# A change to a kernel

A Trainium2 kernel in raw Bass. Each change is traced through the code before it is run; then its result is given, and at the end why.

## The inputs

From the reference program:

~~~python
D_MODEL = 1024
BATCH = 1
SEQ = 1024
DEPTH = 1
DEC_BATCH = 8
DEC_SEQ = 1
PAST_LEN = 8192
PAGE_SIZE = 128
N_META = 16
MIX_WIDTH = D_MODEL
CONV_CH = MIX_WIDTH // 2
CONV_WIDTH = 3
RET_HEADS = 4
QK_DIM = (MIX_WIDTH // 2) // RET_HEADS
V_DIM = (MIX_WIDTH // 2) // RET_HEADS
RET_WIDTH = RET_HEADS * V_DIM
CHUNK = 128
D_FF = 4 * D_MODEL
ROPE_BASE = 10000.0
EPS = 1e-6
IN_WIDTHS = (CONV_CH, CONV_CH, CONV_CH, RET_HEADS * QK_DIM, RET_HEADS * QK_DIM, RET_WIDTH, RET_WIDTH)
IN_TOTAL = sum(IN_WIDTHS)
SPLITS = tuple(int(s) for s in np.cumsum(IN_WIDTHS)[:-1])
kernel_name = "hymba_conv_retention_decode_step"
_drawn_inputs = setup_inputs
def setup_inputs(seed: int = 0) -> dict:
    key = jax.random.key(seed)
    ks = jax.random.split(key, 16)
    f32 = jnp.float32
    return {
        "x_prompt": jax.random.normal(ks[0], (BATCH, SEQ, D_MODEL), f32),
        "x_sample": jax.random.normal(ks[1], (DEC_BATCH, DEC_SEQ, D_MODEL), f32),
        "cache_conv": jax.random.normal(ks[2], (DEPTH, DEC_BATCH, CONV_WIDTH - 1, CONV_CH), f32),
        "state_ret": 0.5 * jax.random.normal(ks[3], (DEPTH, DEC_BATCH, RET_HEADS, QK_DIM, V_DIM), f32),
        "meta_tokens": jax.random.normal(ks[4], (N_META, D_MODEL), f32),
        "norm_mix": 1.0 + 0.02 * jax.random.normal(ks[5], (DEPTH, D_MODEL), f32),
        "w_in": jax.random.normal(ks[6], (DEPTH, D_MODEL, IN_TOTAL), f32) * D_MODEL ** -0.5,
        "conv_w": jax.random.normal(ks[7], (DEPTH, CONV_WIDTH, CONV_CH), f32) * CONV_WIDTH ** -0.5,
        "w_out": jax.random.normal(ks[8], (DEPTH, MIX_WIDTH, D_MODEL), f32) * MIX_WIDTH ** -0.5,
        "norm_mlp": 1.0 + 0.02 * jax.random.normal(ks[9], (DEPTH, D_MODEL), f32),
        "w_up": jax.random.normal(ks[10], (DEPTH, D_MODEL, D_FF), f32) * D_MODEL ** -0.5,
        "w_down": jax.random.normal(ks[11], (DEPTH, D_FF, D_MODEL), f32) * D_FF ** -0.5,
        "norm_final": 1.0 + 0.02 * jax.random.normal(ks[12], (D_MODEL,), f32),
    }
def setup_inputs(seed=0):
    import zlib
    import numpy as np
    out = dict(_drawn_inputs(seed))
    spreads = {}
    factors = {'norm_mlp': 3.573, 'norm_final': 2.859}
    for name, (base, spread) in spreads.items():
        noise = np.random.default_rng([zlib.crc32(name.encode()), seed]).standard_normal(out[name].shape)
        drawn = base * np.exp(spread * noise) if base else spread * noise
        out[name] = __import__('jax').numpy.asarray(drawn.astype(out[name].dtype))
    for name, factor in factors.items():
        out[name] = (out[name] * factor).astype(out[name].dtype)
    return out
~~~

## The kernel

This version passes the check below. Parts that the changes do not touch are left out, as marked.

~~~python
from contextlib import ExitStack
import concourse.bass as bass
import numpy as np
from concourse import mybir
from concourse.alu_op_type import AluOpType as ALU
F32 = mybir.dt.float32
F32R = mybir.dt.float32r
ACT = mybir.ActivationFunctionType
P = 128
D = 1024
META = 16
SEQ = 1024
SAMPLES = 8
PAST = 8192
HEADS = 4
DFF = 4 * D
EPS = 1e-6
DK = 128
KT = D // P
PROMPT = META + SEQ
COLS = PROMPT + SAMPLES
XT = -(-COLS // P)
LAST = COLS - (XT - 1) * P
TAIL = PROMPT - (XT - 1) * P
NT = 3
TW = (COLS - META) // NT
START = [META + TW * t for t in range(NT)]
INUNITS = 6
CH = D // 2
SCALE = float(DK) ** -0.5
U0, C0, B0, Q0, K0, V0, G0 = (4 * i for i in range(7))
GMIX, GMLP, CW, CACHE = 0, KT, 2 * KT, 2 * KT + 12
PROWS = CACHE + SAMPLES * 2 * 4
GAM, GAMP, GAMT, KDEC, KDECT = range(5)
G_IN = XT
G_HEAD = INUNITS * NT
G_OUT = G_IN + HEADS * G_HEAD
U_IN = KT
U_OUT = U_IN + HEADS * INUNITS
LOADS_OUT = [1 + 2 * HEADS] * 3 + [1]
HALF = (COLS - META) // 2
TQ = HALF // 2
SEQ_OUT = [(n, l) for n in range(KT) for l in ((0, 1) if n < 4 else (1, 0))]
GROUPS = len(SEQ_OUT)
TILE_OUT = [(n, t) for n in range(KT) for t in ((0, 1, 2) if n < 4 else (2, 1, 0))]
TILES = len(TILE_OUT)
A_OP = ((0, 0), 1, (0, 1), 2, 0, (1, 1), 3)
BANK = (0, 1, 0, 1, 2, 1, 2)
STARTS = (True, True, False, False, True, False, False)
UNITS = DFF // P // 2
LASTU = UNITS - 1
BLOCKS = 8
DN = [(b, n, (0, 1)) for b in range(BLOCKS) for n in range(4 if b < BLOCKS - 1 else 1)] + [(BLOCKS - 1, n, (t,)) for t in range(2) for n in range(1, 4)]
ND = len(DN)
NW = 4 * BLOCKS
FINAL_AT = {(NW, 4): 0, (NW, 6): 1, (NW + 1, 3): 2, (NW + 1, 6): 3, (NW + 2, 2): 4}
NORM_AT = {(NW, 6): (0, 0), (NW + 1, 0): (0, 1), (NW + 1, 2): (1, 0), (NW + 1, 3): (1, 1), (NW + 1, 6): (2, 0), (NW + 2, 0): (2, 1),
           (NW + 2, 2): (3, 0), (NW + 2, 3): (3, 1), (NW + 2, 5): (4, 2)}
EARLY_AT = (NW + 2, 5)
def dn_slot(wi):
    return wi - NW + 4 if wi >= NW - 2 else 1 if wi > 4 and wi % 2 else 0
ACC = [[(4, 1), (5, 1), (6, 1), (7, 1)], [(0, 1), (7, 0), (1, 1), (2, 1)], [(0, 0), (3, 1), (1, 0), (2, 0)], [(3, 0), (4, 0), (5, 0), (6, 0)]]
OF_STEP = (None, 1, 0, 3, 3, 2, 1)
FIRST_AT = (2, 3, 4, 6)
def cols(half):
    c0 = META + HALF * half
    return c0, c0 + HALF
MID_HIGH = ({11: 0, 13: 1, 15: 2, 17: 3, 20: 4, 21: 5, 22: 6}, {4: 0, 6: 1, 8: 2, 12: 3, 15: 4, 19: 5, 22: 6})
MID_LOW = ({12: 0, 15: 1, 17: 2, 19: 3, 22: 4, 24: 5, 26: 6}, {6: 0, 9: 1, 12: 2, 16: 3, 19: 4, 23: 5, 26: 6})
def wide(t, first=0):
    return (first, START[0] + TW) if t == 0 else (START[t], START[t] + TW)
CONV0 = META - 2
def unit_cols(n, t):
    return wide(t) if n < 1 else narrow(t) if n < 2 else wide(t, CONV0) if n < 4 else narrow(t)
def narrow(t):
    return START[t], START[t] + TW
WARM = (7, 3)
AHEAD = {}
# ... lines 79 to 81 left out
EDGE = (0, 2 * P + 4, HALF)
FINAL = [(l, c, c + P) for l in range(2) for c in (0, P)] + [(None, 2 * P, EDGE[1]), (0, EDGE[1], 388), (1, EDGE[1], 388), (1, 388, HALF), (0, 388, HALF)]
REST, FIRST_LATE = 4, 5
EARLY_F, LATE_F = (0, 1, 2, 4, 5, 6), (3, 7)
Y_FREE = {4: 1, 5: 1, 6: 1, 7: 1, 8: 3}
def dn_cols(ts):
    return (0, HALF) if len(ts) == 2 else (EDGE[ts[0]], EDGE[ts[0] + 1])
def final_count(i):
    return i + 1 + (i >= FIRST_LATE)
def chunk_step(half):
    return half - 15 if 15 <= half <= 15 + XT else None
def tok(i):
    return P * i, min(P * i + P, COLS)
def program(nc, io):
    ctx = ExitStack()
    with ctx:
        place = [16512]
        def at(name, shape, dt, offset):
            return nc.alloc_sbuf_tensor_at(name, [P, *shape], dt, offset=offset)
        def region(size):
            here = place[0]
            place[0] = here + -(-size // 32) * 32
            assert place[0] <= 229344, place[0]
            return here
        def sem(name):
            return ctx.enter_context(nc.semaphore(name))
        W4 = 4 * COLS
        a = region(2 * KT * W4)
        x_hi = at("x_hi", [KT, COLS], F32R, a)
        x_lo = at("x_lo", [KT, COLS], F32R, a + KT * W4)
# ... lines 112 to 126 left out
        OP = 4 * 4 * HALF
# ... lines 128 to 136 left out
        x_raw = at("x_raw", [3, D], F32, t)
# ... lines 138 to 152 left out
        S = at("S", [P], F32, region(512))
# ... lines 154 to 157 left out
        ident = at("ident", [P], F32, ident_at)
# ... lines 159 to 168 left out
        O_END = o + 4 * OP
        S_LAST = z0 + 4 * OP
        S_NEXT = S_LAST + 4 * 2 * HALF
        assert S_NEXT + 4 * HALF <= ident_at
        OP_HI = (z0, a + 2 * OP, a, y, z0 + 2 * OP, y + 2 * OP, o)
        OP_LO = (z0 + OP, a + 3 * OP, a + OP, y + OP, z0 + 3 * OP, y + 3 * OP, o + OP)
# ... lines 175 to 182 left out
        SLOT = [w2 + 4096 * i for i in range(4)] + [o2 + 4096 * i for i in range(3)]
# ... lines 184 to 194 left out
        def mid_place(par, j, lo):
            at_q = 7 * par + j
            return (OP_LO if lo else OP_HI)[at_q // 2] + OP // 2 * (at_q % 2)
# ... lines 198 to 200 left out
        SECOND = [w, w + 2048, w + 4096, w + 6144, w2 + 14336, o2 + OP, region(2048)]
        FREE = [mid_place(0, j, lo) for j in range(7) for lo in range(2)]
        def dn_place(n, i):
            if n == 0:
                return SLOT[i // 2] + 2048 * (i % 2)
            if n == 1:
                return SECOND[i]
            return FREE[(7 * (n - 2) + i) // 2] + 2048 * ((7 * (n - 2) + i) % 2)
# ... lines 209 to 215 left out
        def hid_half(n, l):
            return hid[:, n, META + HALF * l:META + HALF * l + HALF]
        def gain_at(n):
            return prm[:, GMLP + n:GMLP + n + 1]
        def acc(n, which):
            row, half = ACC[n][which]
            return hid[:, row, META + HALF * half:META + HALF * half + HALF]
        h_dram = nc.dram_tensor("h_dram", (P, KT, COLS - META), F32, kind="Internal").ap()
        s_dram = nc.dram_tensor("s_dram", (COLS - META,), F32, kind="Internal").ap()
        rx_dram = nc.dram_tensor("rx_dram", (XT * P,), F32, kind="Internal").ap()
        r_dram = nc.dram_tensor("r_dram", (COLS - META,), F32, kind="Internal").ap()
        m_dram = nc.dram_tensor("m_dram", (UNITS, P, 7, HALF), F32, kind="Internal").ap()
        pair = [ctx.enter_context(nc.psum_tensor(f"pair{i}", [P, 2, 512], F32)) for i in range(4)]
        bank = [pair[i // 2][:, i % 2, :] for i in range(8)]
        MAIN = bank[0:3]
        O_B, SC_B, KT_B, S_B, SMP_B = bank[3:8]
        XT_B = [(bank[3], bank[4]), (bank[5], bank[6])]
        x_in, x_half, wv_first = [sem(f"x_in{i}") for i in range(3)], sem("x_half"), sem("wv_first")
        raw_in = [sem(f"raw_in{i}") for i in range(4)]
        ident_in, mix_in, prm_in, tab_in = sem("ident_in"), sem("mix_in"), sem("prm_in"), sem("tab_in")
        vs_out, state_in, vbc_in, gain_in = sem("vs_out"), sem("state_in"), sem("vbc_in"), sem("gain_in")
        state_out, S_out, conv_out = sem("state_out"), sem("S_out"), sem("conv_out")
        y_stored = [sem(f"y_stored{i}") for i in range(4)]
        const_set, prm_t, prm_ready = sem("const_set"), sem("prm_t"), sem("prm_ready")
        xT_done, xhi_done, xlo_done = sem("xT_done"), sem("xhi_done"), sem("xlo_done")
# ... lines 241 to 272 left out
        def stores(passes, parity):
            return 16 * ((passes + 1 - parity) // 2)
        def wait_alone(engine, semaphore, value):
            engine.wait_ge(semaphore, value)
            engine.sem_inc(passed, 1)
        w_in_t = io["w_in"][0].rearrange("(k p) n -> p k n", p=P)
# ... lines 279 to 282 left out
        IN_TILES = [K0, Q0, U0, C0, G0, B0]
        K_ORDER = [k for k in range(KT) if k != HEADS - 1] + [HEADS - 1]
        def raw_loaded_in(h, n):
            return 16 * (2 + n // 3) + 32 * h
        def half_bank(i):
            return bank[BANK[i]]
        def tiles_of(gi):
            return 3 * (gi // 2) + 2 + gi % 2
        def final_bank(i):
            return pair[(3, 2, 3, 2, 3, 2, 1, 0, 3)[i]]
        def final_rows(i):
            l, c0, c1 = FINAL[i]
            return (c1 - c0) * (2 if l is None else 1)
        def unit(slot, ktiles):
            return w_raw[:, slot, :].rearrange("p (k n) -> p k n", k=ktiles)
        block = ctx.enter_context(nc.Block())
        @block.sync
        def _(sp):
            def load_x(i):
                if i >= 3:
                    sp.wait_ge(xlo_done, 2 * (i - 2))
                    sp.wait_ge(ssqx_done, i - 2)
                s = i % 3
                if i == 0:
                    sp.dma_start(x_raw[META:P, s, 0:CH], xp[0:P - META, 0:CH]).then_inc(x_half, 16)
                    sp.dma_start(ident[:, :], io["ident"]).then_inc(ident_in, 16)
                    sp.dma_start(unit(0, 2)[:, 0:1, :], w_in_t[:, 0:1, V0 * P:(V0 + 4) * P]).then_inc(wv_first, 16)
                    sp.dma_start(x_raw[META:P, s, CH:D], xp[0:P - META, CH:D]).then_inc(x_in[s], 16)
                    sp.dma_start(unit(0, 2)[:, 1:2, :], w_in_t[:, 1:2, V0 * P:(V0 + 4) * P]).then_inc(raw_in[0], 16)
                elif i == XT - 1:
                    sp.dma_start(x_raw[0:TAIL, s, :], xp[SEQ - TAIL:SEQ, :]).then_inc(x_in[s], 16)
                    sp.dma_start(x_raw[TAIL:LAST, s, :], xs.rearrange("b s d -> (b s) d")).then_inc(x_in[s], 16)
                else:
                    sp.dma_start(x_raw[:, s, :], xp[P * i - META:P * i - META + P, :]).then_inc(x_in[s], 16)
            load_x(0)
            def load_v(u):
                sp.dma_start(unit(u, 2), w_in_t[:, 2 * u:2 * u + 2, V0 * P:(V0 + 4) * P]).then_inc(raw_in[u], 16)
            load_v(1)
            load_v(2)
# ... lines 322 to 335 left out
            with sp.Fori(0, HEADS) as h:
                for n in range(INUNITS):
                    wait_alone(sp, w_ready, INUNITS * h + (U_IN + n - 2))
                    sp.dma_start(unit(n % 3, KT), w_in_t[:, :, bass.ds(h * P + IN_TILES[n] * P, P)]).then_inc(raw_in[n % 3], 16)
                    if n == 3:
                        wait_alone(sp, y_ready, 3 * h + 3)
# ... lines 342 to 345 left out
            def load_out(n):
                sp.wait_ge(w_ready, U_OUT + n - 1)
                sp.dma_start(unit(n % 2, KT), w_out_t[:, :, P * n:P * n + P]).then_inc(raw_in[n % 2], 16)
            def load_up(u):
                for i in range(2):
                    c0 = P * (u + UNITS * i)
                    sp.dma_start(up_raw[u % 2][:, i, :, :], w_up_t[:, :, c0:c0 + P]).then_inc(up_in[u % 2], 16)
            def save_h(n):
                sp.wait_ge(h_done, 3 * n + 3)
                sp.dma_start(h_dram[:, n, :], hid[:, n, META:COLS]).then_inc(h_saved[n], 16)
# ... lines 356 to 376 left out
            def store_row(q, j):
                which = (0, 6, 2).index(j)
                sp.wait_ge(mid_set, 4 * q + which + 1)
                sp.dma_start(m_dram[q, :, j, :], hid_half(j, 0)).then_inc((first_saved, c22_saved, c21_saved)[which][q % 2], 16)
            def store_sums(q):
                sp.wait_ge(mid_sums, 4 * q + 4)
                sp.dma_start(m_dram[q, :, 3:6, :], hid[:, 3:6, META:META + HALF]).then_inc(rest_saved[q % 2], 16)
                sp.dma_start(m_dram[q, :, 1, :], hid_half(1, 0)).then_inc(rest_saved[q % 2], 16)
            def load_down(wi):
                b, n = wi // 4, wi % 4
                for i in range(2):
                    for j in range(2):
                        c0 = P * (n + 4 * i)
                        sp.dma_start(dn_raw[wi % 2][:, 2 * i + j, :, :], w_down_t[:, 16 * j + 2 * b:16 * j + 2 * b + 2, c0:c0 + P]).then_inc(dn_in[wi % 2], 16)
# ... lines 391 to 406 left out
            def load_h(n, i):
                which = (1, 0, 3, 2)[i]
                f, l = n + 4 * (which // 2), which % 2
                if n:
                    sp.wait_ge(dn_read, 7 * (n - 1) + FIRST_AT[i])
                sp.dma_start(h_in[:, i, :], h_dram[:, f, HALF * l:HALF * l + HALF]).then_inc(h_back[i], 16)
# ... lines 413 to 441 left out
            def load_mids(wi):
                b, n = wi // 4, wi % 4
                if b < BLOCKS - 1:
                    for j in ((2,), (3, 4), (5, 6), ())[n] if b == 0 else ((0, 1, 2), (3, 4), (5, 6), ())[n]:
                        load_mid(7 * (b + 1) + j)
# ... lines 447 to 484 left out
        def _(pool):
            g = nc.gpsimd
            def gain(slot, loaded, gtile, ktiles=KT, k0=0):
                pool.wait_ge(raw_in[slot], loaded)
                wt = unit(slot, ktiles)
                gb = prm[:, gtile + k0:gtile + k0 + ktiles].unsqueeze(2).to_broadcast([P, ktiles, 1024 // ktiles])
                g.tensor_tensor(wt, wt, gb, ALU.mult).then_inc(w_gained, 1)
# ... lines 492 to 534 left out
            def residual(n):
                g.tensor_tensor(hid[:, n, META:COLS], x_hi[:, n, META:COLS], x_lo[:, n, META:COLS], ALU.add).then_inc(xs_done, 1)
            def up_sum(u, i):
# ... lines 538 to 552 left out
                elif i == 1:
                    pool.wait_ge(up_sums, 4 * u + 1)
                    g.tensor_tensor(sums[1][:, :], sums[0][:, :], a11, ALU.subtract).then_inc(up_sums, 1)
                elif i == 2:
                    g.tensor_tensor(sums[2][:, :], a21, a11, ALU.subtract).then_inc(up_sums, 1)
                else:
                    pool.wait_ge(up_sums, 4 * u + 2)
                    g.tensor_tensor(sums[3][:, :], a12, sums[1][:, :], ALU.subtract).then_inc(up_sums, 1)
            pool.wait_ge(main_done, G_OUT)
            pool.wait_ge(ylo_done, 6)
# ... lines 563 to 573 left out
            def down_sum(wi):
# ... lines 575 to 583 left out
                pool.wait_ge(dn_sums, 4 * wi + 1)
                g.tensor_tensor(dn_s[1][:, :, :], dn_s[0][:, :, :], a11, ALU.subtract).then_inc(dn_sums, 1)
                g.tensor_tensor(dn_s[2][:, :, :], a11, a21, ALU.subtract).then_inc(dn_sums, 1)
                pool.wait_ge(dn_sums, 4 * wi + 2)
                g.tensor_tensor(dn_s[3][:, :, :], a12, dn_s[1][:, :, :], ALU.subtract).then_inc(dn_sums, 1)
            def down_low(wi, i):
                n = dn_slot(wi)
                src = dn_raw[wi % 2][:, 2 * A_OP[i][0] + A_OP[i][1], :, :] if i in (0, 2, 5) else dn_s[A_OP[i]][:, :, :]
                pool.wait_ge(dn_high, 7 * wi + i + 1)
                g.tensor_tensor(dn_lo[n][i][:, :, :], src, dn_hi[n][i][:, :, :], ALU.subtract).then_inc(dn_ready, 1)
            for wi in range(NW):
                down_sum(wi)
                for i in range(7):
                    down_low(wi, i)
            def close(q):
                b, n, ts = DN[q]
                c0, c1 = dn_cols(ts)
                for which, seen in ((2, 1), (1, 2), (3, 5)):
                    pool.wait_ge(dn_read, 7 * q + (seen if q >= NW else 7))
                    c = acc(n, which)[:, c0:c1]
                    g.tensor_tensor(c, c, a1[:, n, c0:c1], ALU.add).then_inc(closed, 1)
            def gather(n):
                for which in range(4):
                    l = which % 2
                    g.tensor_copy(rest_f[:, n + 4 * (which // 2), 4 * l:4 * l + 4], acc(n, which)[:, 2 * P:EDGE[1]]).then_inc(gathered, 1)
# ... lines 609 to 615 left out
        def _(act):
            s = nc.scalar
            def high(slot, dst_slot, used, dst=w_hi):
                if used is not None:
                    act.wait_ge(main_done, used)
                s.activation(dst[:, dst_slot, :], w_raw[:, slot, :], ACT.Copy).then_inc(w_high, 1)
            act.dma_start(x_raw[0:META, 0, :], meta).then_inc(x_half, 16)
            act.dma_start(prm_raw[GMIX:GMIX + KT, :], io["norm_mix"].rearrange("l (k p) -> (l k) p", p=P)).then_inc(mix_in, 16)
            act.sem_inc(state_out, 16)
            act.sem_inc(S_out, 16)
            def x_high(i, halves=(0, 1)):
                c0, c1 = tok(i)
                for hf in halves:
                    act.wait_ge(xT_done, 2 * i + hf + 1)
                    src = XT_B[i % 2][hf][:, :].rearrange("p (k c) -> p k c", c=P)[:, :, 0:c1 - c0]
                    if i == XT - 1:
                        s.activation(x_end[:, 4 * hf:4 * hf + 4, 0:LAST], src, ACT.Copy)
                        s.activation(x_end[:, 4 * hf:4 * hf + 4, LAST:32], src[:, :, 0:32 - LAST], ACT.Copy)
                    s.activation(x_hi[:, 4 * hf:4 * hf + 4, c0:c1], src, ACT.Copy).then_inc(xhi_done, 1)
            for i in range(XT):
                rows = tok(i)[1] - tok(i)[0]
                if i > 1:
                    x_high(i)
                if i == 0:
                    x_high(0, (0,))
                    act.wait_ge(prm_t, 1)
                    s.activation(prm[:, 0:KT], SMP_B[:, 0:KT], ACT.Copy).then_inc(prm_ready, 1)
                    act.wait_ge(prm_ready, 1)
                    for k in range(KT):
                        if k == 2:
                            x_high(0, (1,))
                        act.wait_ge(raw_in[k // 2] if k else wv_first, 16)
                        s.activation(wv_hi[:, k, :], unit(k // 2, 2)[:, k % 2, :], ACT.Copy, scale=prm[:, GMIX + k:GMIX + k + 1]).then_inc(w_high, 1)
                    act.wait_ge(prm_t, 2)
                    s.activation(prm[:, KT:PROWS], SMP_B[:, KT:PROWS], ACT.Copy).then_inc(prm_ready, 1)
                    x_high(1)
                if i == 0:
                    act.wait_ge(x_half, 32)
                act.wait_ge(x_in[i % 3], 16 * (i // 3 + 1) + 16 * (i == XT - 1))
                s.activation(q_dec[0:rows, 0:D], x_raw[0:rows, i % 3, :], ACT.Square, accum_out=ssq_x[0:rows, i:i + 1]).then_inc(ssqx_done, 1)
                act.wait_ge(ssqx_done, i + 1)
                if i == 0:
# ... lines 658 to 660 left out
            act.wait_ge(prm_t, 3)
            s.activation(r_rows[0:XT, :], SMP_B[0:XT, 0:P], ACT.Copy).then_inc(prm_ready, 1)
            act.wait_ge(prm_ready, 3)
            act.dma_start(rx_dram.rearrange("(c p) -> c p", p=P), r_rows[0:XT, :]).then_inc(rx_moved, 16)
# ... lines 665 to 685 left out
            def y_high(parts, l):
                c0, c1 = cols(l)
                for k0, k1 in parts:
                    ins = s.activation(y_hi[:, k0:k1, l, :], y_raw[:, k0:k1, c0:c1], ACT.Copy)
                ins.then_inc(yhi_done, 1)
            def head(h, last):
                for n in range(INUNITS):
                    if n + 1 < INUNITS or not last:
                        act.wait_ge(w_gained, INUNITS * h + n + 2)
                    else:
                        act.wait_ge(raw_in[0], 16 * (LOADS_OUT[0] + 1))
                    high((n + 1) % 3 if n + 1 < INUNITS else 0, (n + 1) % 2, G_HEAD * h + (G_IN + NT * n))
                    for t in range(NT):
# ... lines 699 to 701 left out
                        if j == 4:
                            act.wait_ge(rot_added, 6 * h + 3)
                            s.activation(k_smp, k_rot[:, PROMPT:COLS], ACT.Copy, scale=SCALE).then_inc(ksmp_ready, 1)
                            s.activation(v_tail[0:TAIL, :].unsqueeze(1), v[0:TAIL, XT - 1:XT, bass.ds(h * P, P)], ACT.Copy).then_inc(vtail_ready, 1)
                        if j == 5:
                            wait_alone(act, state_in, 16 * h + 16)
# ... lines 708 to 747 left out
            def square(gi):
                n, l = SEQ_OUT[gi]
                act.wait_ge(h_done, tiles_of(gi))
                if gi == 0:
                    act.wait_ge(S_out, 16 * HEADS + 16)
                if gi > 2:
                    act.wait_ge(ssq_done, gi - 2)
                s.activation(ssq_h[:, l, :] if n == 0 else h_sq[:, :], hid_half(n, l), ACT.Square).then_inc(hsq_done, 1)
            def first_block(k):
                if k:
                    act.wait_ge(t1_done, k)
                s.activation(b_one[:, :], hid_half(k, 0), ACT.Copy, scale=gain_at(k)).then_inc(one_done, 1)
# ... lines 760 to 772 left out
            def block_split(i):
                act.wait_ge(t3_done if i == 3 else t4_done, 4)
                act.wait_ge(main_done, G_OUT + TILES)
                n0 = 0 if i == 3 else 4
                s.activation(b_hi[i][:, :, :], hid[:, n0:n0 + 4, META:META + HALF], ACT.Copy).then_inc(op_high[i], 1)
            def std_rows(t):
                act.wait_ge(sum_done, t + 1)
                if t == 1:
                    act.wait_ge(ssq_done, GROUPS - 2)
                s.activation(std_row[t][0:1, :, :], pair[3][0:1, :, 0:TQ], ACT.Sqrt, scale=1.0 / D, bias=eps[0:1, :]).then_inc(std2_done, 1)
            def up_source(u, i):
                if i in (0, 2, 5):
                    r, c = A_OP[i]
                    return up_raw[u % 2][:, r, 4 * c:4 * c + 4, :]
                return (up_s if u else up_s0)[A_OP[i]][:, :].rearrange("p (k n) -> p k n", n=P)
            def up_split(u, i):
                if u:
                    act.wait_ge(up_done, 7 * (u - 1) + i + 1)
                else:
                    act.wait_ge(main_done, G_OUT + TILES - (3 if i < 2 else 0))
                if i in (0, 2, 5):
                    act.wait_ge(up_in[u % 2], 32 * (u // 2 + 1))
                else:
                    act.wait_ge(up_sums, 4 * u + A_OP[i] + 1)
                s.activation(up_hi[i][:, :, :], up_source(u, i), ACT.Copy).then_inc(up_high, 1)
# ... lines 798 to 833 left out
            def mid_split(m):
                b, j = m // 7, m % 7
                act.wait_ge(mid_in[j], 16 * (b + 1))
                for half in range(2):
                    s.activation(m_hi[b % 2][j][:, half, :], m_raw[b % 2][j][:, half, :], ACT.Copy).then_inc(mid_high, 1)
            def squared(q, which):
                act.wait_ge(up_scaled, 4 * q + which + 1)
                x = (hid_half(0, 0), hid_half(6, 0), hid_half(2, 0), hid_half(3, 1))[which]
                s.activation(x, x, ACT.Square).then_inc(mid_set, 1)
            up_split(0, 2)
            SPLITS = {(0, 0): ((0, 3),), (0, 1): ((0, 4),), (0, 2): ((0, 5),), (0, 3): ((0, 6),), (0, 4): ((1, 0),), (0, 5): ((1, 1), (1, 2), (1, 3)),
# ... lines 845 to 887 left out
            for q, (b, n, ts) in enumerate(DN):
                for i in range(7):
                    if b < BLOCKS - 1 and 7 * n + i in MID_HIGH[b > 0]:
                        mid_split(7 * (b + 1) + MID_HIGH[b > 0][7 * n + i])
                    if b == 0 and i == 0:
                        act.wait_ge(dn_done, 7 * q + 1)
                        s.activation(a1[:, n, :].rearrange("p (t c) -> p t c", c=TQ), pair[BANK[0]][:, :, 0:TQ], ACT.Copy).then_inc(a1_copied, 1)
                    if q == 0 and i == 0:
                        mid_split(6)
# ... lines 897 to 919 left out
            END = len(FINAL) - 1
# ... lines 921 to 924 left out
        def _(dve):
            d = nc.vector
            def low(slot, dst_slot, high_count, lo=w_lo, hi=w_hi):
                dve.wait_ge(w_high, high_count)
                d.tensor_tensor(lo[:, dst_slot, :], w_raw[:, slot, :], hi[:, dst_slot, :], ALU.subtract).then_inc(w_ready, 1)
            dve.sem_inc(y_ready, 3)
            d.memset(eps, EPS).then_inc(const_set, 1)
            d.memset(ones[:, :], 1.0).then_inc(const_set, 1)
            d.memset(rstd_x[:, XT - 1:XT], 0.0).then_inc(const_set, 1)
            def read_v(i):
                rows = tok(i)[1] - tok(i)[0]
                dve.wait_ge(rstdx_done, i + 1)
                dve.wait_ge(main_done, i + 1)
                src = MAIN[i % 3][0:rows, :]
                if i == XT - 1:
                    d.tensor_copy(vt[0:rows, :], MAIN[i % 3][32:32 + rows, :]).then_inc(pack_ready, 1)
                    dve.wait_ge(pack_ready, 3)
                    d.tensor_tensor(vt[0:rows, :], src, vt[0:rows, :], ALU.add).then_inc(pack_ready, 1)
                    dve.wait_ge(pack_ready, 4)
                    src = vt[0:rows, :]
                d.tensor_scalar(v[0:rows, i, :], src, rstd_x[0:rows, i:i + 1], None, ALU.mult).then_inc(main_read, 1)
            def row_rms(i):
                rows = tok(i)[1] - tok(i)[0]
                dve.wait_ge(stdx_done, i + 1)
                d.reciprocal(rstd_x[0:rows, i:i + 1], std_x[0:rows, i:i + 1]).then_inc(rstdx_done, 1)
            dve.wait_ge(ident_in, 16)
            def x_low(i, halves=(0, 1)):
                c0, c1 = tok(i)
                for hf in halves:
                    dve.wait_ge(xhi_done, 2 * i + hf + 1)
                    src = XT_B[i % 2][hf][:, :].rearrange("p (k c) -> p k c", c=P)[:, :, 0:c1 - c0]
                    if i == XT - 1:
                        d.tensor_tensor(x_end[:, 4 * hf:4 * hf + 4, 32:32 + LAST], src, x_hi[:, 4 * hf:4 * hf + 4, c0:c1], ALU.subtract).then_inc(pack_ready, 1)
                    d.tensor_tensor(x_lo[:, 4 * hf:4 * hf + 4, c0:c1], src, x_hi[:, 4 * hf:4 * hf + 4, c0:c1], ALU.subtract).then_inc(xlo_done, 1)
            for i in range(XT):
                if i > 1:
                    x_low(i)
                if i == 0:
                    x_low(0, (0,))
                    for k in range(KT):
                        if k == 2:
                            x_low(0, (1,))
                        dve.wait_ge(w_high, k + 1)
                        d.scalar_tensor_tensor(out=wv_lo[:, k, :], in0=unit(k // 2, 2)[:, k % 2, :], scalar=prm[:, GMIX + k:GMIX + k + 1],
                                               in1=wv_hi[:, k, :], op0=ALU.mult, op1=ALU.subtract).then_inc(w_ready, 1)
                    x_low(1)
                if i >= 2:
                    read_v(i - 2)
# ... lines 973 to 979 left out
            OWN = 5
# ... lines 981 to 997 left out
            def y_low(parts, l, count):
                c0, c1 = cols(l)
                dve.wait_ge(yhi_done, count)
                for k0, k1 in parts:
                    d.tensor_tensor(y_lo[:, k0:k1, c0:c1], y_raw[:, k0:k1, c0:c1], y_hi[:, k0:k1, l, :], ALU.subtract).then_inc(ylo_done, 1)
            def head(h, last):
                own = [0]
                def mine(ins):
                    own[0] += 1
                    ins.then_inc(dve_own, 1)
                    dve.wait_ge(dve_own, OWN * h + own[0])
                most, rest = ((0, HEADS - 1), (HEADS, KT)), ((HEADS - 1, HEADS),)
# ... lines 1010 to 1072 left out
                            def cw(r):
                                return prm[:, bass.ds(h + (CW + 4 * r), 1)]
                            def cache(r):
                                rows_ = prm[:, CACHE:PROWS].rearrange("p (b r c) -> p r c b", b=SAMPLES, r=2)
                                return rows_[:, r, bass.ds(h, 1), :]
# ... lines 1078 to 1080 left out
                            def cucols(c0, c1):
                                return cu[:, c0:c1].unsqueeze(1)
# ... lines 1083 to 1096 left out
            def halves(x):
                return x.rearrange("p (t c) -> p t c", c=TQ)
            def out_read(j):
                n, t = TILE_OUT[j]
                dve.wait_ge(main_done, G_OUT + j + 1)
                dve.wait_ge(xs_done, n + 1)
                hc = hid[:, n, START[t]:START[t] + TW]
                d.tensor_tensor(hc, bank[j % 6][:, 0:TW], hc, ALU.add).then_inc(h_done, 1)
            def square_sum(gi):
                l = SEQ_OUT[gi][1]
                dve.wait_ge(hsq_done, gi + 1)
                if gi > 2:
                    dve.wait_ge(ssq_done, gi - 2)
                d.tensor_tensor(ssq_h[:, l, :], ssq_h[:, l, :], h_sq[:, :], ALU.add).then_inc(ssq_done, 1)
# ... lines 1111 to 1132 left out
            def op_rest(i, k):
                n = k + 4 if i in (2, 6) else k
                dve.wait_ge(op_high[i], k + 1)
                src = hid_half(n, 1 if i in (1, 4, 6) else 0)
                if i in (1, 4):
                    if i == 4:
                        dve.wait_ge(conv_out, 48)
                    d.tensor_tensor(b_lo[i][:, k, :], src, b_hi[i][:, k, :], ALU.subtract).then_inc(op_low[i], 1)
                else:
                    d.scalar_tensor_tensor(out=b_lo[i][:, k, :], in0=src, scalar=gain_at(n), in1=b_hi[i][:, k, :], op0=ALU.mult, op1=ALU.subtract).then_inc(op_low[i], 1)
            def block_rest(i):
                dve.wait_ge(op_high[i], 1)
                n0 = 0 if i == 3 else 4
                d.tensor_tensor(b_lo[i][:, :, :], hid[:, n0:n0 + 4, META:META + HALF], b_hi[i][:, :, :], ALU.subtract).then_inc(op_low[i], 1)
            def up_low(u, i):
                dve.wait_ge(up_high, 7 * u + i + 1)
                if i in (0, 2, 5):
                    r, c = A_OP[i]
                    src = up_raw[u % 2][:, r, 4 * c:4 * c + 4, :]
                else:
                    src = (up_s if u else up_s0)[A_OP[i]][:, :].rearrange("p (k n) -> p k n", n=P)
                d.tensor_tensor(up_lo[i][:, :, :], src, up_hi[i][:, :, :], ALU.subtract).then_inc(up_ready, 1)
            COMBINES = {2: ((1, 0),), 4: ((1, 1),), 6: ((1, 2),), 8: ((1, 3), (2, 0)), 9: ((3, 0),), 10: ((2, 1),), 11: ((3, 1),), 12: ((2, 2),),
                        13: ((3, 2),), 14: ((2, 3),)}
            RESTS = {0: ((0, 0),), 2: ((0, 1),), 3: ((4, 0),), 4: ((0, 2),), 5: ((4, 1),), 6: ((0, 3),), 7: ((4, 2),), 9: ((4, 3), (1, 0)), 10: ((2, 0),),
# ... lines 1158 to 1183 left out
            def mid_low(m, half):
                b, j = m // 7, m % 7
                dve.wait_ge(mid_high, 2 * m + half + 1)
                d.tensor_tensor(m_lo[b % 2][j][:, half, :], m_raw[b % 2][j][:, half, :], m_hi[b % 2][j][:, half, :], ALU.subtract).then_inc(mid_ready, 1)
            def split(x):
                return x.rearrange("p (t c) -> p t c", c=TQ)
# ... lines 1190 to 1192 left out
            def scaled(q, which):
                x = (b11, b22, b21, b12)[which]
                src = pair[0][:, :, 0:TQ] if q and which == 0 else x
                if which:
                    dve.wait_ge(up_read, 5 * q + which + 2)
                if q == 0:
                    if which == 0:
                        dve.wait_ge(x_copied, 1)
                    dve.wait_ge(r_in, 16)
                d.scalar_tensor_tensor(out=x, in0=src, scalar=0.0, in1=r_cols[which % 2], op0=ALU.max, op1=ALU.mult).then_inc(up_scaled, 1)
# ... lines 1203 to 1218 left out
            LOWS = {(0, 0): (), (0, 1): ((0, 4),), (0, 2): (), (0, 3): (), (0, 4): ((0, 6),), (0, 5): ((1, 0), (1, 1)), (0, 6): ((1, 2), (1, 3)),
# ... lines 1220 to 1289 left out
            def split(x):
                return x.rearrange("p (t c) -> p t c", c=TQ)
            def final_norm(i, part=None):
# ... lines 1293 to 1305 left out
                elif part < 2:
# ... lines 1307 to 1309 left out
                    if part or i == len(FINAL) - 1:
                        ins.then_inc(f_ready, 1)
            def first_sums():
                dve.wait_ge(fsq_done, FIRST_LATE + 1)
                d.tensor_scalar(eps_p, ssq_p, 1.0 / D, EPS, ALU.mult, ALU.add).then_inc(frstd_done, 1)
            for q, (b, n, ts) in enumerate(DN):
                c0, c1 = dn_cols(ts)
                def split(x):
                    return x.unsqueeze(1) if len(ts) == 1 else x.rearrange("p (t c) -> p t c", c=TQ)
                for i in range(7):
# ... lines 1320 to 1340 left out
                    elif b == 0 and i in (1, 2, 3, 5):
                        k = (1, 2, 3, 5).index(i)
                        dve.wait_ge(h_back[k], 16 * n + 16)
                        d.tensor_tensor(to, src, split(h_in[:, k, :]), ALU.add).then_inc(dn_read, 1)
                    else:
                        if i == 4:
                            dve.wait_ge(dn_read, 7 * q + 4)
                        if q >= NW and i >= 5:
                            dve.wait_ge(closed, 3 * (q - NW + 4) + i - 4)
                        d.tensor_tensor(to, src, to, ALU.add).then_inc(dn_read, 1)
                    if q == 0 and 1 <= i < 5:
                        mid_low(5 + (i - 1) // 2, (i - 1) % 2)
# ... lines 1353 to 1369 left out
        def _(pe):
            m_ = nc.tensor
            def three(out, pairs, waits=None, middle=None):
                for i, (sh, sl, mh, ml) in enumerate(pairs):
                    if waits and i in waits:
                        pe.wait_ge(*waits[i])
                    m_.matmul(out, sh, mh, start=i == 0, stop=False)
                    m_.matmul(out, sh, ml, start=False, stop=False)
                    ins = m_.matmul(out, sl, mh, start=False, stop=i == len(pairs) - 1)
                    if middle and i == len(pairs) // 2 - 1:
                        middle()
                return ins
            def transposes(i, ks=range(KT)):
                c0, c1 = tok(i)
                rows = c1 - c0
                if i:
                    pe.wait_ge(x_in[i % 3], 16 * (i // 3 + 1) + 16 * (i == XT - 1))
                if i >= 2:
                    pe.wait_ge(xlo_done, 2 * i - 2)
                for k in ks:
                    if i == 0 and k == 0:
                        pe.wait_ge(x_half, 32)
                    if i == 0 and k == 4:
                        pe.wait_ge(x_in[0], 16)
                    ins = m_.transpose(XT_B[i % 2][k // 4][:, P * (k % 4):P * (k % 4) + rows], x_raw[0:rows, i % 3, P * k:P * k + P], ident[0:rows, 0:rows])
                    if k % 4 == 3:
                        ins.then_inc(xT_done, 1)
            def v_rows(i):
                c0, c1 = tok(i)
                if i:
                    pe.wait_ge(xlo_done, 2 * i + 2)
                if i >= 3:
                    pe.wait_ge(main_read, i - 2)
                if i == XT - 1:
                    pe.wait_ge(pack_ready, 2)
                    for k in range(KT):
                        m_.matmul(MAIN[i % 3][0:56, :], x_end[:, k, :], wv_hi[:, k, :], start=k == 0, stop=False, skip_group_check=True)
                    for k in range(KT):
                        ins = m_.matmul(MAIN[i % 3][0:LAST, :], x_end[:, k, 0:LAST], wv_lo[:, k, :], start=False, stop=k == KT - 1, skip_group_check=True)
                    ins.then_inc(main_done, 1)
                    return
                out = MAIN[i % 3][0:c1 - c0, :]
                if i == 0:
                    for k in range(KT):
                        if k == 1:
                            transposes(0, range(4, KT))
                        if k == KT - 2:
                            pe.wait_ge(prm_in, 48)
                            m_.transpose(SMP_B[:, 0:PROWS], prm_raw[0:PROWS, :], ident[0:PROWS, 0:PROWS]).then_inc(prm_t, 1)
                            transposes(1)
                        pe.wait_ge(w_high, k + 1)
                        pe.wait_ge(xlo_done, 1 + k // 4)
                        m_.matmul(out, x_hi[:, k, c0:c1], wv_hi[:, k, :], start=k == 0, stop=False)
                        m_.matmul(out, x_lo[:, k, c0:c1], wv_hi[:, k, :], start=False, stop=False)
                        if k:
                            pe.wait_ge(w_ready, k)
                            m_.matmul(out, x_hi[:, k - 1, c0:c1], wv_lo[:, k - 1, :], start=False, stop=False)
                    pe.wait_ge(w_ready, KT)
                else:
                    for k in range(KT):
                        m_.matmul(out, x_hi[:, k, c0:c1], wv_hi[:, k, :], start=k == 0, stop=False)
                        m_.matmul(out, x_lo[:, k, c0:c1], wv_hi[:, k, :], start=False, stop=False)
                        if k < KT - 1:
                            m_.matmul(out, x_hi[:, k, c0:c1], wv_lo[:, k, :], start=False, stop=False)
                m_.matmul(out, x_hi[:, KT - 1, c0:c1], wv_lo[:, KT - 1, :], start=False, stop=True).then_inc(main_done, 1)
            def keep_warm(n):
                for _ in range(n):
                    m_.matmul(MAIN[2][:, 0:P], ones[:, :], ones[:, :], start=True, stop=True)
            pe.wait_ge(const_set, 2)
            keep_warm(WARM[0])
            pe.wait_ge(ident_in, 16)
            transposes(0, range(4))
            pe.wait_ge(mix_in, 16)
            m_.transpose(SMP_B[:, 0:KT], prm_raw[0:KT, :], ident[0:KT, 0:KT]).then_inc(prm_t, 1)
            keep_warm(WARM[1])
            for i in range(XT):
                v_rows(i)
                if i + 2 < XT:
                    transposes(i + 2)
                if i == XT - 2:
                    pe.wait_ge(rstdx_done, XT)
                    m_.transpose(SMP_B[0:XT, 0:P], rstd_x, ident[:, :]).then_inc(prm_t, 1)
            def w_pairs(slot, src_hi, src_lo, a0, a1, order=range(KT), width=P, n0=0, hi=w_hi, lo=w_lo):
                return [(hi[:, slot, width * k + n0:width * k + n0 + P], lo[:, slot, width * k + n0:width * k + n0 + P],
                         src_hi[:, k, a0:a1], src_lo[:, k, a0:a1]) for k in order]
            def retention(h, step):
# ... lines 1456 to 1473 left out
                if step < XT:
# ... lines 1475 to 1480 left out
                    m_.matmul(SC_B[0:rows, 0:rows], k_rot[:, c0:c0 + rows], q_dec[:, c0:c0 + rows], start=True, stop=True)
                    m_.transpose(KT_B[0:rows, 0:P], k_rot[:, c0:c0 + rows], ident[:, :]).then_inc(score_done, 1)
            def head(h, last):
                for n in range(INUNITS):
                    pe.wait_ge(w_ready, INUNITS * h + (U_IN + n + 1))
                    for t in range(NT):
# ... lines 1487 to 1490 left out
                        if chunk_step(2 * j) is not None:
                            def middle():
                                retention(h, chunk_step(2 * j))
                        three(MAIN[t][:, 0:a1 - a0], w_pairs(n % 2, x_hi, x_lo, a0, a1), middle=middle).then_inc(main_done, 1)
                        if chunk_step(2 * j + 1) is not None:
                            retention(h, chunk_step(2 * j + 1))
                        if j == 12:
                            pe.wait_ge(state_new, h + 1)
                            pe.wait_ge(rot_added, 6 * h + 6)
                            for b in range(SAMPLES):
                                ins = m_.matmul(SMP_B[:, b:b + 1], state[:, b, :], q_rot[:, PROMPT + b:PROMPT + b + 1], start=True, stop=True)
                            ins.then_inc(smp_done, 1)
                        if j == 13:
                            pe.wait_ge(smp_read, 2 * h + 1)
                            m_.matmul(SMP_B[:, SAMPLES:2 * SAMPLES], ones[:, :], sq_smp[:, :], start=True, stop=True).then_inc(smp_done, 1)
                        if j == 14:
                            pe.wait_ge(o_normed, h + 1)
                            pe.wait_ge(S_ready, 9 * h + 9)
                            for c in range(XT):
# ... lines 1510 to 1512 left out
                                if c in (3, 7, 8):
                                    ins.then_inc(yT_done, 1)
            with pe.Fori(0, HEADS - 1) as h:
                head(h, False)
# ... lines 1517 to 1519 left out
            for h in range(HEADS):
                ins = m_.transpose(SMP_B[0:2 + SAMPLES, P * h:P * h + P], c_tail[:, h, :], ident[:, :])
            ins.then_inc(ctailT_done, 1)
            def out_tile(j):
                n, t = TILE_OUT[j]
# ... lines 1525 to 1544 left out
            def row_sums(t):
                pe.wait_ge(ssq_done, GROUPS - 2)
                pe.wait_ge(crows_ready, 1)
                if t:
                    pe.wait_ge(std2_done, 1)
                for l in range(2):
                    ins = m_.matmul(pair[3][:, l, 0:TQ], ones[:, :], ssq_h[:, l, TQ * t:TQ * t + TQ], start=True, stop=True)
                ins.then_inc(sum_done, 1)
            for j in range(TILES):
                out_tile(j)
            def product(to, shs, sls, mhs, mls, i):
                last = len(mhs) - 1
                more = not STARTS[i]
                for k in range(len(mhs)):
                    m_.matmul(to, shs[k], mhs[k], start=STARTS[i] and k == 0, stop=False, skip_group_check=more)
                    m_.matmul(to, shs[k], mls[k], start=False, stop=False, skip_group_check=more)
                    ins = m_.matmul(to, sls[k], mhs[k], start=False, stop=k == last, skip_group_check=more)
                return ins
# ... lines 1563 to 1671 left out
_INS = ["x_prompt", "x_sample", "cache_conv", "state_ret", "meta_tokens", "norm_mix", "w_in", "conv_w",
        "w_out", "norm_mlp", "w_up", "w_down", "norm_final"]
_OUTS = {
# ... lines 1675 to 1681 left out
def kernel(**inputs):
# ... lines 1683 to 1690 left out
    for name, a in arrays.items():
        io[name[:-5]] = nc.dram_tensor(name, a.shape, mybir.dt.from_np(a.dtype), kind="ExternalInput").ap()
    for name, shape in _OUTS.items():
        io[name] = nc.dram_tensor(name + "_dram", shape, F32, kind="ExternalOutput").ap()
    io["v_smp"] = nc.dram_tensor("v_smp_dram", (SAMPLES, CH), F32, kind="Internal").ap()
# ... lines 1696 to 1699 left out
~~~

## The check

Each version is built for the chip and then run in the instruction-level simulator with its race detector on. The run must end, and the outputs must be finite and agree with the reference within bounds. A version can fail by a data race, a semaphore race, a deadlock, NaN or inf, wrong values, a read of memory that it has not written, or a refusal by the build. The simulator fills memory that was never written with NaN and refuses most reads of bytes that still belong to an earlier tile. The race detector takes semaphore waits and drains, with what follows from them, as order. Queue order serves between TensorE's matmuls and transposes, except in the row-tile case below; on another engine it does not order a compute instruction's write after an earlier compute instruction's read, whatever the distance. It also counts as data races, when nothing orders them, two engines on one PSUM bank and 32-partition quadrant, reads included; two matmuls from different row tiles of one tiling mode into one bank and quadrant; and two Pool instructions in which different Q7 cores both read or both write the same 16 partitions, the cores being counted from each operand's start partition. A wait on an engine's compute instruction covers its earlier compute instructions. Most reads of SBUF or PSUM bytes last written under another tensor's name are refused, padding included.

## Change 1, to the kernel above

~~~diff
--- before.py
+++ after.py
@@ -90,6 +90,7 @@
     return i + 1 + (i >= FIRST_LATE)
 def chunk_step(half):
     return half - 15 if 15 <= half <= 15 + XT else None
+PIECES = ((0, 2), (2, 4), (4, KT))
 def tok(i):
     return P * i, min(P * i + P, COLS)
 def program(nc, io):
@@ -230,6 +231,7 @@
         MAIN = bank[0:3]
         O_B, SC_B, KT_B, S_B, SMP_B = bank[3:8]
         XT_B = [(bank[3], bank[4]), (bank[5], bank[6])]
+        FIRST_B = (bank[3], bank[5], bank[4])
         x_in, x_half, wv_first = [sem(f"x_in{i}") for i in range(3)], sem("x_half"), sem("wv_first")
         raw_in = [sem(f"raw_in{i}") for i in range(4)]
         ident_in, mix_in, prm_in, tab_in = sem("ident_in"), sem("mix_in"), sem("prm_in"), sem("tab_in")
@@ -300,15 +302,15 @@
         def _(sp):
             def load_x(i):
                 if i >= 3:
-                    sp.wait_ge(xlo_done, 2 * (i - 2))
+                    sp.wait_ge(xlo_done, 2 * (i - 2) + 1)
                     sp.wait_ge(ssqx_done, i - 2)
                 s = i % 3
                 if i == 0:
                     sp.dma_start(x_raw[META:P, s, 0:CH], xp[0:P - META, 0:CH]).then_inc(x_half, 16)
                     sp.dma_start(ident[:, :], io["ident"]).then_inc(ident_in, 16)
                     sp.dma_start(unit(0, 2)[:, 0:1, :], w_in_t[:, 0:1, V0 * P:(V0 + 4) * P]).then_inc(wv_first, 16)
+                    sp.dma_start(unit(0, 2)[:, 1:2, :], w_in_t[:, 1:2, V0 * P:(V0 + 4) * P]).then_inc(raw_in[0], 16)
                     sp.dma_start(x_raw[META:P, s, CH:D], xp[0:P - META, CH:D]).then_inc(x_in[s], 16)
-                    sp.dma_start(unit(0, 2)[:, 1:2, :], w_in_t[:, 1:2, V0 * P:(V0 + 4) * P]).then_inc(raw_in[0], 16)
                 elif i == XT - 1:
                     sp.dma_start(x_raw[0:TAIL, s, :], xp[SEQ - TAIL:SEQ, :]).then_inc(x_in[s], 16)
                     sp.dma_start(x_raw[TAIL:LAST, s, :], xs.rearrange("b s d -> (b s) d")).then_inc(x_in[s], 16)
@@ -623,10 +625,15 @@
             act.dma_start(prm_raw[GMIX:GMIX + KT, :], io["norm_mix"].rearrange("l (k p) -> (l k) p", p=P)).then_inc(mix_in, 16)
             act.sem_inc(state_out, 16)
             act.sem_inc(S_out, 16)
+            def x_high_first(piece):
+                k0, k1 = PIECES[piece]
+                act.wait_ge(xT_done, piece + 1)
+                src = FIRST_B[piece][:, :].rearrange("p (k c) -> p k c", c=P)[:, k0 % 4:k0 % 4 + k1 - k0, :]
+                s.activation(x_hi[:, k0:k1, 0:P], src, ACT.Copy).then_inc(xhi_done, 1)
             def x_high(i, halves=(0, 1)):
                 c0, c1 = tok(i)
                 for hf in halves:
-                    act.wait_ge(xT_done, 2 * i + hf + 1)
+                    act.wait_ge(xT_done, 2 * i + hf + 2)
                     src = XT_B[i % 2][hf][:, :].rearrange("p (k c) -> p k c", c=P)[:, :, 0:c1 - c0]
                     if i == XT - 1:
                         s.activation(x_end[:, 4 * hf:4 * hf + 4, 0:LAST], src, ACT.Copy)
@@ -637,13 +644,13 @@
                 if i > 1:
                     x_high(i)
                 if i == 0:
-                    x_high(0, (0,))
+                    x_high_first(0)
                     act.wait_ge(prm_t, 1)
                     s.activation(prm[:, 0:KT], SMP_B[:, 0:KT], ACT.Copy).then_inc(prm_ready, 1)
                     act.wait_ge(prm_ready, 1)
                     for k in range(KT):
-                        if k == 2:
-                            x_high(0, (1,))
+                        if k in (1, 2):
+                            x_high_first(k)
                         act.wait_ge(raw_in[k // 2] if k else wv_first, 16)
                         s.activation(wv_hi[:, k, :], unit(k // 2, 2)[:, k % 2, :], ACT.Copy, scale=prm[:, GMIX + k:GMIX + k + 1]).then_inc(w_high, 1)
                     act.wait_ge(prm_t, 2)
@@ -948,10 +955,15 @@
                 dve.wait_ge(stdx_done, i + 1)
                 d.reciprocal(rstd_x[0:rows, i:i + 1], std_x[0:rows, i:i + 1]).then_inc(rstdx_done, 1)
             dve.wait_ge(ident_in, 16)
+            def x_low_first(piece):
+                k0, k1 = PIECES[piece]
+                dve.wait_ge(xhi_done, piece + 1)
+                src = FIRST_B[piece][:, :].rearrange("p (k c) -> p k c", c=P)[:, k0 % 4:k0 % 4 + k1 - k0, :]
+                d.tensor_tensor(x_lo[:, k0:k1, 0:P], src, x_hi[:, k0:k1, 0:P], ALU.subtract).then_inc(xlo_done, 1)
             def x_low(i, halves=(0, 1)):
                 c0, c1 = tok(i)
                 for hf in halves:
-                    dve.wait_ge(xhi_done, 2 * i + hf + 1)
+                    dve.wait_ge(xhi_done, 2 * i + hf + 2)
                     src = XT_B[i % 2][hf][:, :].rearrange("p (k c) -> p k c", c=P)[:, :, 0:c1 - c0]
                     if i == XT - 1:
                         d.tensor_tensor(x_end[:, 4 * hf:4 * hf + 4, 32:32 + LAST], src, x_hi[:, 4 * hf:4 * hf + 4, c0:c1], ALU.subtract).then_inc(pack_ready, 1)
@@ -960,10 +972,10 @@
                 if i > 1:
                     x_low(i)
                 if i == 0:
-                    x_low(0, (0,))
+                    x_low_first(0)
                     for k in range(KT):
-                        if k == 2:
-                            x_low(0, (1,))
+                        if k in (1, 2):
+                            x_low_first(k)
                         dve.wait_ge(w_high, k + 1)
                         d.scalar_tensor_tensor(out=wv_lo[:, k, :], in0=unit(k // 2, 2)[:, k % 2, :], scalar=prm[:, GMIX + k:GMIX + k + 1],
                                                in1=wv_hi[:, k, :], op0=ALU.mult, op1=ALU.subtract).then_inc(w_ready, 1)
@@ -1385,19 +1397,20 @@
                 if i:
                     pe.wait_ge(x_in[i % 3], 16 * (i // 3 + 1) + 16 * (i == XT - 1))
                 if i >= 2:
-                    pe.wait_ge(xlo_done, 2 * i - 2)
+                    pe.wait_ge(xlo_done, 2 * i - 1)
                 for k in ks:
                     if i == 0 and k == 0:
                         pe.wait_ge(x_half, 32)
                     if i == 0 and k == 4:
                         pe.wait_ge(x_in[0], 16)
-                    ins = m_.transpose(XT_B[i % 2][k // 4][:, P * (k % 4):P * (k % 4) + rows], x_raw[0:rows, i % 3, P * k:P * k + P], ident[0:rows, 0:rows])
-                    if k % 4 == 3:
+                    to = FIRST_B[k // 2 if k < 4 else 2] if i == 0 else XT_B[i % 2][k // 4]
+                    ins = m_.transpose(to[:, P * (k % 4):P * (k % 4) + rows], x_raw[0:rows, i % 3, P * k:P * k + P], ident[0:rows, 0:rows])
+                    if k % 4 == 3 or (i == 0 and k == 1):
                         ins.then_inc(xT_done, 1)
             def v_rows(i):
                 c0, c1 = tok(i)
                 if i:
-                    pe.wait_ge(xlo_done, 2 * i + 2)
+                    pe.wait_ge(xlo_done, 2 * i + 3)
                 if i >= 3:
                     pe.wait_ge(main_read, i - 2)
                 if i == XT - 1:
@@ -1418,7 +1431,7 @@
                             m_.transpose(SMP_B[:, 0:PROWS], prm_raw[0:PROWS, :], ident[0:PROWS, 0:PROWS]).then_inc(prm_t, 1)
                             transposes(1)
                         pe.wait_ge(w_high, k + 1)
-                        pe.wait_ge(xlo_done, 1 + k // 4)
+                        pe.wait_ge(xlo_done, 1 + (k // 2 if k < 4 else 2))
                         m_.matmul(out, x_hi[:, k, c0:c1], wv_hi[:, k, :], start=k == 0, stop=False)
                         m_.matmul(out, x_lo[:, k, c0:c1], wv_hi[:, k, :], start=False, stop=False)
                         if k:
@@ -1438,9 +1451,10 @@
             pe.wait_ge(const_set, 2)
             keep_warm(WARM[0])
             pe.wait_ge(ident_in, 16)
-            transposes(0, range(4))
+            transposes(0, range(2))
             pe.wait_ge(mix_in, 16)
             m_.transpose(SMP_B[:, 0:KT], prm_raw[0:KT, :], ident[0:KT, 0:KT]).then_inc(prm_t, 1)
+            transposes(0, range(2, 4))
             keep_warm(WARM[1])
             for i in range(XT):
                 v_rows(i)
~~~

### Trace

1. The hunks, in the diff's order:
   - `PIECES` splits tile 0's eight k-blocks into (0,2), (2,4) and (4,8).
   - `FIRST_B = (bank[3], bank[5], bank[4])` gives those pieces PSUM banks.
   - `load_x`: its `xlo_done` wait rises by one. For tile 0, the `raw_in[0]` weight DMA moves before the `x_in[0]` DMA.
   - ACT: `x_high_first` is added, the `x_high` wait on `xT_done` rises by one, and the pieces are called at start, k=1 and k=2.
   - DVE: `x_low_first` is added, the `x_low` wait on `xhi_done` rises by one, with the same call points.
   - PE `transposes`: new destination for i=0, an extra `xT_done` increment at k=1, and an `xlo_done` wait of 2i-1.
   - PE `v_rows`: waits of 2i+3, and for tile 0 `1 + (k // 2 if k < 4 else 2)`.
   - PE start: transposes k 0,1, then the `norm_mix` transpose into `SMP_B`, then transposes k 2,3.

2. Indices. `FIRST_B[k // 2 if k < 4 else 2]` sends k=0,1 to bank 3, columns 0-255; k=2,3 to bank 5, columns 256-511; and k=4..7 to bank 4, columns 0-511. The readers slice `k0 % 4:k0 % 4 + k1 - k0`, which is 0:2, 2:4 and 0:4 of each bank. Every element read was written by a transpose of that piece. Unwritten halves of banks 3 and 5 are not read for tile 0. Source and destination are both [P, 2 or 4, 128]. Each DVE `tensor_tensor` has one PSUM input and one SBUF input, which stays within the Trainium skill's PSUM limit of one PSUM tensor input.

3. Counts of `xT_done`. Tile 0 increments at k=1, 3 and 7, giving 3. Tile 1 gives 4 and 5. Tile i gives 2i+2 and 2i+3. `x_high` waits 2i+hf+2: tile 1 waits 4 and 5, tile 4 waits 10 and 11, and tile 8 waits 18 and 19. These match. The first pieces wait 1, 2, 3, which also match, since the calls run range(2), range(2,4), range(4,8) in that order.

4. Counts of `xhi_done` and `xlo_done`. Each gets 3 for tile 0 and 2 for each later tile, totalling 19. `x_low` waits 2i+hf+2, which matches. `v_rows(i)` waits 2i+3: tile 1 at 5, tile 8 at 19. The last is exactly the total, so it can be reached. `load_x(i)` reuses tile i-3's slot and needs 2(i-3)+3 = 2(i-2)+1. For i=3 that is 3, and for i=8 it is 13; the printed value agrees. That wait covers the DVE subtract, which waits on ACT, which waits on the transposes, so PE's reads of `x_raw` are ordered too. `ssqx_done` still covers ACT's square.

5. Does `transposes(1)` overwrite bank 5 while piece 1 is still being read? This bank is the new sharing: `XT_B[1][0]` is bank 5, and `transposes(1)` has no `xlo_done` wait, because that is only for `i >= 2`. It is called in `v_rows(0)` at `if k == KT - 2:`, so at k=6, before that trip's own waits. Trips k=4 and 5 have already executed `pe.wait_ge(xlo_done, 3)`. DVE's third increment comes after its second, and a wait on an engine's compute instruction covers its earlier compute ones. The second is the subtract reading bank 5, and it waited for `xhi_done` 2, so ACT's read is ordered as well. The trip at k=2 also waited for 2 directly. No overlap remains.

6. Reuse of banks 3 and 4: `transposes(2)` is issued after `v_rows(0)` and waits 2*2-1 = 3, all three pieces read. `transposes(3)` writes banks 5 and 6 and waits 5, tile 1 finished. `transposes(8)` waits 15; tile 6 ends at 15. These hold.

7. Bank conflicts during tile 0. The skill on PSUM forbids two engines on one bank and quadrant at once, reads included. ACT may read bank 3 while PE writes bank 7 (`SMP_B`) and then bank 5, which are distinct. DVE reads bank 3 only after `xhi_done` 1, so ACT has left it; ACT then reads bank 7 or bank 5. ACT's bank 5 read waits `xT_done` 2, after both transposes there; PE is then on bank 2 (`keep_warm`), bank 0 or bank 4. DVE on bank 5 follows `xhi_done` 2, while ACT may be on bank 4 after `xT_done` 3. DVE on bank 4 follows `xhi_done` 3. `pair[2]` holds both 4 and 5, but they are separate 2 KiB banks. No pair meets.

8. Bank 7: the second `SMP_B` transpose comes at k=6, after `w_high` 6. ACT's copy from `SMP_B` precedes its `w_high` 1 on the same engine and was itself waited through `prm_ready`. It is ordered.

9. Can the interleaving deadlock? PE does k 0,1, waits `mix_in`, transposes `norm_mix`, and does k 2,3, needing from ACT only the two DMAs it issues at its start and from DVE only the first memsets behind `const_set`. ACT takes piece 0, waits `prm_t` 1, then makes `w_high` 1 after `wv_first`. Its k=1 trip waits `xT_done` 2, already issued by PE. Its k=2 trip waits `xT_done` 3, which PE issues at its k=1 start after needing `w_high` 1, `xlo_done` 1 and SP's `x_in[0]` DMA. DVE gives `xlo_done` 1 from piece 0 before any weight wait, then `w_ready` 1 after `w_high` 1.

10. Continuing: PE at k=1 needs `w_high` 2, which ACT makes after piece 1 and `raw_in[0]` 16. At k=2 PE needs `xlo_done` 2, which DVE makes before its `w_high` 2 wait. At k=4 PE needs 3, which comes from ACT's k=2 trip and DVE's k=2 trip, reached after `w_high` 2. ACT's later `prm_t` 2 and `x_high(1)` follow its whole weight loop and need PE at k=6, which needs `w_high` 6 at most. No cycle appears.

11. Are matmul operands ready? k=0,1 wait for `xlo_done` 1, covering x_hi and x_lo of blocks 0,1; k=2,3 wait 2; k=4..7 wait 3. The delayed `x_hi[:, k - 1]` with `wv_lo` uses an already covered block. Values equal those of the old split.

12. DMA reorder and input waits. `raw_in[0]` still gets 16 from one DMA and `x_in[0]` 16 from another, to different bytes, so the swap changes no count. k=0..3 use columns below `CH`=512, covered by `x_half` 32, which is waited at k=0 before the second call; k=4 still waits `x_in[0]`.

13. Left-out lines could hold further waits on `xT_done`, `xhi_done` or `xlo_done`; none is printed, so none is counted. PE itself has waited the full 19 before the heads.

14. The riskiest new access is the `transposes(1)` write of bank 5 after piece 1's readers; `pe.wait_ge(xlo_done, 1 + (k // 2 if k < 4 else 2))` at k=2 to 5 closes it. Counts, banks and progress hold on all printed paths, so the forecast is that the version passes.

Verdict before the run: it passes the check (chance of passing: 92 in 100).

### Result

The version passed the check.

## Why change 1 passed

A near version failed with a data race:

~~~text
PsumBankConflict: PSUM bank conflict (core 0): Activation READ(pair1) and the earlier PE WRITE(pair1) both use PSUM bank 3, partitions 0-31, and nothing orders them: the earlier instruction is PE instruction #12 and engine Activation is only synchronized with PE instructions through #9.
Prior Instruction I-7014 :  PE Matmult out=[dt.float32@pair1_set+896:[[1024, 128], [1, 128]]] in=[dt.float32@ident_90_set:[[128, 128], [1, 128]], dt.float32@x_raw_68_set+384:[[3072, 128], [1, 128]]] start_tensor_calc=True stop_tensor_calc=True is_transpose=True tile_size=(128, 128) tile_position=(0, 0)  update:S[xT_done]++1
[cut]
~~~

From that version to this one:

~~~diff
--- before.py
+++ after.py
@@ -232,4 +232,5 @@
         O_B, SC_B, KT_B, S_B, SMP_B = bank[3:8]
         XT_B = [(bank[3], bank[4]), (bank[5], bank[6])]
+        FIRST_B = (bank[3], bank[5], bank[4])
         x_in, x_half, wv_first = [sem(f"x_in{i}") for i in range(3)], sem("x_half"), sem("wv_first")
         raw_in = [sem(f"raw_in{i}") for i in range(4)]
@@ -628,5 +629,5 @@
                 k0, k1 = PIECES[piece]
                 act.wait_ge(xT_done, piece + 1)
-                src = XT_B[0][k0 // 4][:, :].rearrange("p (k c) -> p k c", c=P)[:, k0 % 4:k0 % 4 + k1 - k0, :]
+                src = FIRST_B[piece][:, :].rearrange("p (k c) -> p k c", c=P)[:, k0 % 4:k0 % 4 + k1 - k0, :]
                 s.activation(x_hi[:, k0:k1, 0:P], src, ACT.Copy).then_inc(xhi_done, 1)
             def x_high(i, halves=(0, 1)):
@@ -958,5 +959,5 @@
                 k0, k1 = PIECES[piece]
                 dve.wait_ge(xhi_done, piece + 1)
-                src = XT_B[0][k0 // 4][:, :].rearrange("p (k c) -> p k c", c=P)[:, k0 % 4:k0 % 4 + k1 - k0, :]
+                src = FIRST_B[piece][:, :].rearrange("p (k c) -> p k c", c=P)[:, k0 % 4:k0 % 4 + k1 - k0, :]
                 d.tensor_tensor(x_lo[:, k0:k1, 0:P], src, x_hi[:, k0:k1, 0:P], ALU.subtract).then_inc(xlo_done, 1)
             def x_low(i, halves=(0, 1)):
@@ -1403,5 +1404,6 @@
                     if i == 0 and k == 4:
                         pe.wait_ge(x_in[0], 16)
-                    ins = m_.transpose(XT_B[i % 2][k // 4][:, P * (k % 4):P * (k % 4) + rows], x_raw[0:rows, i % 3, P * k:P * k + P], ident[0:rows, 0:rows])
+                    to = FIRST_B[k // 2 if k < 4 else 2] if i == 0 else XT_B[i % 2][k // 4]
+                    ins = m_.transpose(to[:, P * (k % 4):P * (k % 4) + rows], x_raw[0:rows, i % 3, P * k:P * k + P], ident[0:rows, 0:rows])
                     if k % 4 == 3 or (i == 0 and k == 1):
                         ins.then_inc(xT_done, 1)
~~~

The easiest place to break is tile 0's second piece. PE now signals `xT_done` after k=1, so ACT may read piece 0 while PE still transposes k=2 and 3. The line that keeps this right is `FIRST_B = (bank[3], bank[5], bank[4])`, used by the transposes and by both readers: piece 0 sits in bank 3, piece 1 in bank 5, piece 2 in bank 4.

In the near version `XT_B[0][k0 // 4]` put pieces 0 and 1 both in bank 3. Its message names an Activation read and an earlier PE transpose at `pair1_set+896`, which is 512 + 384, the k=3 block of bank 3. ACT was synchronized only through PE #9, the transpose was #12. The read is likely piece 0's, since it waits only `xT_done` 1. The columns differ, but the rule is one bank and 32-partition quadrant; it comes from the message, the stated check and the Trainium skill's PSUM page.

Bank 5 is also the destination of `transposes(1)`. That call comes at k=6, after PE has waited `xlo_done` 3 at k=4, so both readers of piece 1 are done.

The trace in hindsight. The forecast was right. Step 7 decided it: the three pieces lie in distinct banks, so PE's writes for k=2,3 miss ACT's read of piece 0. Step 5 closed the one new sharing, bank 5 with `transposes(1)`. Recounted: `xT_done`, `xhi_done` and `xlo_done` each reach 3 + 2·8 = 19, and `v_rows(8)` waits 19. `load_x(3)` waits 3 and `load_x(8)` waits 13. `transposes(3)` waits 5, `transposes(8)` 15, where tile 6 ends. Step 13 set aside left-out lines without guessing; the pass settles that doubt for the simulator. Behaviour on a chip: not run.

To carry over. When a change signals part of a PSUM tile earlier so that another engine can read it, check that the producer's remaining writes go to another bank or 32-partition quadrant, not merely other columns, or wait for that reader, and that a new bank's next writer waits for the piece's readers.
